# A change to a kernel

A Trainium2 kernel in raw Bass. Each change is traced through the code before it is run; then its result is given, and at the end why.

## The inputs

From the reference program:

~~~python
D_MODEL = 4096
BATCH = 1
SEQ = 256
DEPTH = 1
MLA_HEADS = 16
Q_LORA_RANK = 1024
KV_LORA_RANK = 512
QK_NOPE_DIM = 128
QK_ROPE_DIM = 64
QK_HEAD_DIM = QK_NOPE_DIM + QK_ROPE_DIM
V_HEAD_DIM = 128
MLA_WIDTH = MLA_HEADS * V_HEAD_DIM
ROPE_THETA = 10000.0
Q_BLOCK = 128
DIL_GROUPS = ((128, 1), (512, 4), (2048, 16))
N_DIL_GROUPS = 3
DSWA_HEADS_PER_GROUP = 8
DSWA_HEADS = N_DIL_GROUPS * DSWA_HEADS_PER_GROUP
DSWA_HEAD_DIM = 128
DSWA_QKV_WIDTH = DSWA_HEADS * DSWA_HEAD_DIM
DSWA_WIDTH = DSWA_HEADS_PER_GROUP * DSWA_HEAD_DIM
REL_BUCKETS = 32
REL_MAX_DISTANCE = 1024
DEEPNORM_ALPHA = (2.0 * DEPTH) ** 0.25
DEEPNORM_BETA = (8.0 * DEPTH) ** -0.25
LN_EPS = 1e-5
RMS_EPS = 1e-6
NEG_INF = -1e30
IN_SPLITS = (
    Q_LORA_RANK,
    KV_LORA_RANK + QK_ROPE_DIM,
    DSWA_QKV_WIDTH,
    DSWA_QKV_WIDTH,
    DSWA_QKV_WIDTH,
    MLA_WIDTH,
    DSWA_WIDTH,
    D_MODEL,
    D_MODEL,
)
IN_WIDTH = sum(IN_SPLITS)
DSWA_V_START = IN_OFFSETS[3]
~~~

The reference program's inputs, by name, type and shape:

~~~text
x: float32 [1, 256, 4096]
emb_ln_g: float32 [4096]
emb_ln_b: float32 [4096]
rel_bias: float32 [32, 24]
w_in: float32 [1, 4096, 22080]
q_a_norm_g: float32 [1, 1024]
w_q_b: float32 [1, 1024, 3072]
kv_a_norm_g: float32 [1, 512]
w_kv_b: float32 [1, 512, 4096]
w_o_mla: float32 [1, 2048, 4096]
w_o_dswa: float32 [1, 1024, 4096]
w_out: float32 [1, 4096, 4096]
ln_g: float32 [1, 4096]
ln_b: float32 [1, 4096]
~~~

## The kernel

This version passes the check below. Parts that the changes do not touch are left out, as marked.

~~~python
import numpy as np
from contextlib import ExitStack, contextmanager
import concourse.bass as bass
from concourse import mybir
F32 = mybir.dt.float32
F32R = mybir.dt.float32r
ALU = mybir.AluOpType
ACT = mybir.ActivationFunctionType
AX = mybir.AxisListType
P = 128
D = 4096
SEQ = 256
TT = SEQ // P
# ... lines 14 to 17 left out
GROUPS = ((128, 1), (512, 4), (2048, 16))
NG, GH = len(GROUPS), 8
DS_W = GH * HD
QKV_W = NG * DS_W
# ... lines 22 to 27 left out
COL_DQ = COL_KVA + KV_RANK + ROPE
COL_DK = COL_DQ + QKV_W
COL_DV = COL_DK + QKV_W
COL_GM = COL_DV + QKV_W
COL_GD = COL_GM + MLA_W
COL_RM = COL_GD + DS_W
COL_RD = COL_RM + D
RES, LEN = TT, P
NDR, NDL = 2 * RES - 1, 2 * LEN - 1
ROWLEN = NDR * NDL
PITCH = 768
CW = 512
RING = 4
XPARTS = D // CW
AHEAD = 3
Z_CUTS = (0, 2, 4, 8, 16, 24, 32)
WARM = 3
# ... lines 45 to 53 stand in the diff
def is_seven(g):
    return g % QUADS in SEVEN
def sevens_before(g):
# ... lines 57 to 85 left out
        self.slots, self.kt, self.width, self.side = slots, kt, width, side
# ... lines 87 to 90 left out
def sections():
    def full(col, per, side, w="in"):
        return Chunk(w, col, per, "h", KT // 2, 2, CW, side)
# ... lines 94 to 96 left out
    half = (KV_RANK + ROPE) // 2
    body = []
    for g in range(NG):
# ... lines 100 to 107 stand in the diff
        Section("start", None,
                [full(COL_QA, 0, "hT")]
                + [Chunk("in", COL_KVA + half * n, 0, "h", KT // 2, 2, half, s) for n, s in ((0, "qa0"), (1, "kva0"))]
                + [full(COL_QA + CW, 0, "kva1")]),
        Section("gates", None,
                [full(COL_GM, 0, "qa1")] + [full(COL_GM + CW * n, 0, f"gm{n - 1}") for n in (1, 2, 3)]),
# ... lines 114 to 116 left out
        Section("dq0", None, [full(COL_DQ, 0, "mla_last")]),
# ... lines 118 to 142 left out
def at(i, per, base):
    return base if i is None else i * per + base
# ... lines 145 to 153 left out
    for ci, c in enumerate(section.chunks):
# ... lines 155 to 157 left out
class Steps:
    def __init__(self, engine, sem):
        self.engine, self.sem, self.n, self.i, self.per = engine, sem, 0, None, 0
    def enter(self, i, per):
        self.i, self.per, self.base = i, per, self.n
    def leave(self, turns_):
        if self.i is not None:
            assert self.n - self.base == self.per, (self.sem, self.n - self.base)
            self.n = self.base + self.per * turns_
            self.i = None
    def done(self, ins):
        ins.then_inc(self.sem, 1)
        self.n += 1
    def wait(self):
        self.engine.wait_ge(self.sem, at(self.i, self.per, self.n))
# ... lines 173 to 179 left out
def z_piece_of(k):
    return [n for n, end in enumerate(Z_CUTS[1:]) if k < end][0]
def bias_dmas(head):
    return TT if head < QUAD else 1
def bias_arrivals(head):
    return 16 * sum(bias_dmas(n) for n in range(head + 1) if n % 2 == head % 2)
def program(nc, x, emb_g, emb_b, rel_bias, w_in, qa_g, w_qb, kva_g, w_kvb, w_om, w_od, w_out, ln_g, ln_b, out):
    ident_c = nc.inline_tensor(np.eye(P, dtype=np.float32), name="identity_const").ap()
# ... lines 188 to 194 stand in the diff
        base = (nc.sbuf_base + 31) // 32 * 32
        OPER = base
        RINGS = OPER + 64 * K
        R_A = RINGS + 48 * K
        R_B = R_A + 32 * K
        R_C = R_B + 16 * K
        SMALL = R_C + 32 * K
        def sb(name, at_, shape, dt=F32):
            return nc.alloc_sbuf_tensor_at(name, shape, dt, offset=at_).ap()
# ... lines 204 to 232 left out
        gm_sb = sb("gm_sb", R_C, [P, TT, MLA_W])
        kva_hi = sb("kva_hi", R_C + 16 * K, [P, KV_RANK // P, SEQ], F32R)
        kva_lo = sb("kva_lo", R_C + 20 * K, [P, KV_RANK // P, SEQ], F32R)
        qa_sb = sb("qa_sb", R_C + 24 * K, [P, TT, Q_RANK])
        q_sb = sb("q_sb", R_C + 24 * K, [P, TT, 2, QHD])
        v_sb = sb("v_sb", R_C + 27 * K, [P, TT, 2, HD])
        qn_hi = sb("qn_hi", R_C + 29 * K, [P, 2, SEQ], F32R)
        a_sb = sb("a_sb", R_C, [P, TT, CW])
        dv_sb = sb("dv_sb", R_C + 4 * K, [P, TT, CW])
        dqT = sb("dqT", R_C + 8 * K, [P, QUAD, SEQ])
# ... lines 243 to 248 stand in the diff
        o = SMALL
        ident = sb("ident", o, [P, P])
# ... lines 251 to 256 left out
        m_sb = sb("m_sb", o + 2944, [P, NG, TT * QUAD])
# ... lines 258 to 261 left out
        TAIL = o + 3328
# ... lines 263 to 282 left out
        sig_m = sb("sig_m", TAIL, [P, TT, CW])
        sig_d = sb("sig_d", TAIL + 4 * K, [P, TT, CW])
# ... lines 285 to 290 left out
        acc = [ctx.enter_context(nc.psum_tensor(f"acc{n}", [P, TT, CW], F32)) for n in range(2)]
        BK = [ctx.enter_context(nc.psum_tensor(f"bank{n}", [P, CW], F32)) for n in range(4)]
        bA, bB, bC, bD = BK
        def sem(name):
            return ctx.enter_context(nc.semaphore(name))
        w_loaded = [sem(f"w_loaded{n}") for n in range(RING)]
        w_hi_ready, w_lo_ready, slot_done, acc_free = (sem(n) for n in ("w_hi_ready", "w_lo_ready", "slot_done", "acc_free"))
        x_loaded = [sem(f"x_loaded{n}") for n in range(XPARTS)]
        consts_loaded, bias_in = sem("consts_loaded"), sem("bias_in")
        vector_step, pool_step, sqrt_ready, var_ready = (sem(n) for n in ("vector_step", "pool_step", "sqrt_ready", "var_ready"))
        gains_ps, gains_ready = sem("gains_ps"), sem("gains_ready")
        z_ready, hT_ps, hT_hi, hT_val, hT_lo = (sem(n) for n in ("z_ready", "hT_ps", "hT_hi", "hT_val", "hT_lo"))
        rows_ps, rows_ready, rows_ready2, rows_stored = (sem(n) for n in ("rows_ps", "rows_ready", "rows_ready2", "rows_stored"))
        sumsq_ready, normed, nT_ps, nT_hi, nT_val, nT_lo = (sem(n) for n in ("sumsq_ready", "normed", "nT_ps", "nT_hi", "nT_val", "nT_lo"))
        kpe_roped, kpe_ps, kpe_hi_ready, kpe_lo_ready = (sem(n) for n in ("kpe_roped", "kpe_ps", "kpe_hi_ready", "kpe_lo_ready"))
        gate_sig = sem("gate_sig")
        (q_evac, q_roped, qnT_ps, qpT_ps, knT_ps, qn_hi_ready, qp_hi_ready, kn_hi_ready, qk_lo_ready, scores, negmax, probs_ready,
         probsT_ps, probsT0, probsT1, o_ps, gated_ready, gT_ps, am_hi_ready, am_lo_ready) = (
            sem(n) for n in ("q_evac", "q_roped", "qnT_ps", "qpT_ps", "knT_ps", "qn_hi_ready", "qp_hi_ready", "kn_hi_ready",
                             "qk_lo_ready", "scores", "negmax", "probs_ready", "probsT_ps", "probsT0", "probsT1", "o_ps",
                             "gated_ready", "gT_ps", "am_hi_ready", "am_lo_ready"))
        (dT_ps, dTA_ready, dTB_ready, dscores, dnegmax, dprobs_ready, dprobsT_ps, dprobsT_ready, do_ps, do_ready,
         mdiff_ready, mexp_ready, mix_ready, bT_ps, b_hi_ready, b_lo_ready) = (
# ... lines 314 to 319 stand in the diff
            sem(n) for n in ("r_sig", "merged", "mT_ps", "mTA_ready", "mTB_ready", "m_hi", "m_lo", "h_done",
                             "ln_zeroed", "ln_raw_loaded", "ln_hi", "ln_lo", "last_ps", "last_taken", "shift_ready", "shift_ps",
# ... lines 322 to 330 stand in the diff
        out_rows = out[0].rearrange("(p t) d -> p t d", t=TT)
        weights = {"in": w_in[0], "qb": w_qb[0], "kvb": w_kvb[0], "om": w_om[0], "od": w_od[0], "out": w_out[0]}
# ... lines 333 to 337 left out
        def offsets(t, n):
            return (acc[0][:, 0, :], acc[0][:, 1, :], bA[:, :], bB[:, :], bC[:, :], acc[1][:, 0, :], acc[1][:, 1, :])[(t * LAST_BLOCKS + n) % 7]
# ... lines 340 to 351 left out
        def chunk_index(section, i, ci):
            return at(i, section.per_chunk, section.chunk0 + ci)
        def wait_slot_done(engine, section, i, n):
            engine.wait_ge(slot_done, at(i, section.per_slot, section.slot0 + n + 1))
        def wait_before_rewrite(engine, semaphore, section, i, n):
            if i is not None or section.slot0 + n >= RING:
                engine.wait_ge(semaphore, at(i, section.per_slot, section.slot0 + n - RING + 1))
# ... lines 359 to 368 left out
        def _(sp):
# ... lines 370 to 373 left out
            def quad_loads():
                for g in range(NQ):
# ... lines 376 to 379 left out
                        sp.wait_ge(slot_done, SEC["start"].per_slot - (2 if g == 2 else 0))
                    elif g >= RAWS and is_seven(g - RAWS):
# ... lines 382 to 388 stand in the diff
            for s in SECTIONS:
                if s.name == "gates":
                    quad_loads()
                with turns(nc, sp, s) as i:
                    first = [c.col if i is None else sp.snap(i * c.per + c.col) for c in s.chunks]
                    bare = [m for c, _, j, m in slots_of(s) if i is not None and j == 0 and c.col == 0]
                    for c, ci, j, n in slots_of(s):
                        if n not in bare:
                            wait_before_rewrite(sp, w_lo_ready, s, i, n + 1 if n + 1 in bare else n)
                        if s.name == "gates" and n == 3:
                            sp.wait_ge(quad_done, NQ - 1)
                        rows = weights[c.w][j * c.kt * P:(j + 1) * c.kt * P]
# ... lines 401 to 407 left out
        def _(pe):
            def product(s, i, c, ci, j, n):
                if j == 0 and (i is not None or s.chunk0 + ci >= 2):
                    pe.wait_ge(acc_free, at(i, s.per_chunk, s.chunk0 + ci - 1))
                pe.wait_ge(w_lo_ready, at(i, s.per_slot, s.slot0 + n + 1))
# ... lines 413 to 429 left out
            def direct_quad(p, q):
# ... lines 431 to 434 left out
                for i in range(2):
                    for t in range(TT):
                        if q == 0 and p:
                            if i == 0 and t == 0:
                                pe.wait_ge(p1_out, p)
# ... lines 440 to 530 left out
            def norm_pair(src, b, event):
                bank = BK[event % 2]
# ... lines 533 to 539 left out
            def mla_side(step, unit1, head1, chunks):
                if step == 1:
                    pe.wait_ge(q_roped, unit1)
                    pe.wait_ge(acc_free, chunks)
# ... lines 544 to 574 left out
                elif step == 6:
                    for hh, ready in ((0, probsT0), (1, probsT1)):
                        pe.wait_ge(ready, unit1)
                        for t in range(TT):
                            for kt in range(TT):
                                ins = pe.matmul(bD[:, (2 * hh + t) * HD:(2 * hh + t + 1) * HD], probsT[:, hh, kt, tok(t)],
                                                v_sb[:, kt, hh, :], start=kt == 0, stop=kt == TT - 1)
                    ins.then_inc(o_ps, 1)
                elif step == 7:
                    pe.wait_ge(gated_ready, unit1)
                    for hh in range(2):
# ... lines 586 to 606 stand in the diff
                            pe.wait_ge(dTB_ready, at(i, 2 * NG, 2 * g + 2))
                        for t in range(TT):
# ... lines 609 to 625 stand in the diff
                                ins = pe.matmul(bD[:, (h % 2) * SEQ + t * P:(h % 2) * SEQ + (t + 1) * P],
                                                dprobsT[:, kt * SEQ + t * P:kt * SEQ + (t + 1) * P], v,
                                                start=kt == 0, stop=kt == kw // P - 1)
                        ins.then_inc(do_ps, 1)
            def side(s, i, c, ci, j):
# ... lines 631 to 644 left out
                elif c.side == "qa1":
                    if j == 6:
                        pe.wait_ge(normed, 2)
                        pe.wait_ge(c_done, 4 * PAIRS)
# ... lines 649 to 651 left out
                    pe.wait_ge(kpe_lo_ready, 1)
                elif c.side in ("mla", "mla_kv", "mla_last"):
# ... lines 654 to 663 stand in the diff
                    if j == 8:
                        pe.wait_ge(mix_ready, at(i, 1, 1))
                    for hh in range(2):
                        for t in range(TT):
                            ins = pe.transpose(BK[j - 8][:, hh * SEQ + t * P:hh * SEQ + (t + 1) * P],
                                               o_sb[:, 0, t, 2 * (j - 8) + hh, :], ident)
                    ins.then_inc(bT_ps, 1)
                elif c.side in ("yd", "yd6", "yd_last") and j in (2, 3):
                    if j == 2:
                        pe.wait_ge(merged, at(i, 1, 1 if i is not None else 7 if c.side == "yd6" else 8))
# ... lines 674 to 680 left out
            pe.transpose(bD[:, 0:NV], vecs[:, :], ident[0:NV, 0:NV]).then_inc(gains_ps, 1)
# ... lines 682 to 684 left out
            for s in SECTIONS:
                if s.name == "gates":
                    column_pairs()
                with turns(nc, pe, s) as i:
                    for c, ci, j, n in slots_of(s):
# ... lines 690 to 698 left out
                        if c.left == "b" and j == 0:
                            pe.wait_ge(b_lo_ready, GH // 2)
# ... lines 701 to 708 left out
            def shift_to_rows(t):
                pe.wait_ge(shift_ready, t + 1)
                pe.transpose(bD[0:ROWS, tok(t)], shift_cols[:, t, 0:ROWS], ident).then_inc(shift_ps, 1)
# ... lines 712 to 730 left out
        def _(act):
# ... lines 732 to 736 left out
            def split_hi(s, i, c, n):
                act.wait_ge(w_loaded[n % RING], at(i, s.per_slot // RING * 16, ((s.slot0 + n) // RING + 1) * 16))
                wait_before_rewrite(act, slot_done, s, i, n)
                w = c.kt * c.width
                act.activation(w_hi[:, n % RING, 0:w], w_raw[:, n % RING, 0:w], ACT.Copy).then_inc(w_hi_ready, 1)
# ... lines 742 to 758 left out
            def t_high(n):
                act.wait_ge(t_made, n + 1)
                act.activation(t_hi[:, n, :, :], t_val[:, :, :], ACT.Copy).then_inc(t_hi_ready, 1)
            def quad_high(g):
                r, h = g % RAWS, g % HIS
                if g >= HIS:
                    act.wait_ge(quad_done, g - HIS + 1)
# ... lines 766 to 773 left out
                act.activation(q_hi[h][:, 0:4, :], q_raw[r][:, :, :], ACT.Copy).then_inc(q_hi_ready, 1)
                if is_seven(g):
                    act.activation(q_hi[h][:, 4:7, :], q_sum[sevens_before(g) % 2][:, :, :], ACT.Copy).then_inc(q_hi_ready, 1)
            def first_product_out(p):
# ... lines 778 to 784 stand in the diff
                    act.wait_ge(c_done, 4 * p + n)
                    act.activation(c, c, ACT.Sigmoid).then_inc(c_gated, 1)
            def column_pairs():
                for g in range(NQ):
                    p, q = g // QUADS, g % QUADS
# ... lines 790 to 796 stand in the diff
                for n in range(AHEAD):
                    split_hi(SEC["gates"], None, SEC["gates"].chunks[0], n)
                gate_pair(PAIRS - 1)
# ... lines 800 to 807 left out
            def mla_side(step, u1, h1, amd):
                if step == 1:
                    act.wait_ge(qnT_ps, u1)
                    act.activation(qn_hi[:, :, :].rearrange("p a b -> p (a b)"), bA[:, :], ACT.Copy).then_inc(qn_hi_ready, 1)
# ... lines 812 to 817 left out
                    act.activation(kn_hi[:, :, :].rearrange("p a b -> p (a b)"), bB[:, :], ACT.Copy).then_inc(kn_hi_ready, 1)
                elif step == 3:
                    for hh, bank in ((0, bD), (1, bA)):
                        act.wait_ge(negmax, h1 + hh)
                        for t in range(TT):
                            c = 2 * hh + t
                            ins = act.activation(probs[:, hh, t, :], bank[:, t * SEQ:(t + 1) * SEQ], ACT.Exp,
                                                 bias=stat[:, 8 + c:9 + c], scale=MLA_SCALE, accum_out=stat[:, 12 + c:13 + c])
                        ins.then_inc(probs_ready, 1)
                elif step == 5:
                    act.wait_ge(probsT_ps, h1 + 1)
                    act.activation(probsT[:, 1, :, :].rearrange("p a b -> p (a b)"), bC[:, :], ACT.Copy).then_inc(probsT1, 1)
                elif step == 7:
                    act.wait_ge(gT_ps, u1)
# ... lines 832 to 847 stand in the diff
            def side(s, i, c, ci, j, n):
                if (c.side, j) in T_STEPS:
# ... lines 850 to 853 left out
                elif c.side == "qa0" and j == 2:
                    act.wait_ge(rows_ps, 1)
                    half = (ROWLEN + 1) // 2
                    act.activation(rowsb[:, 0:half], bA[0:NG * GH, 0:half], ACT.Copy).then_inc(rows_ready, 1)
                elif c.side == "kva1":
                    if j == 1:
                        act.wait_ge(acc_free, 3)
# ... lines 861 to 865 left out
                    if j == 8:
                        act.wait_ge(kpe_ps, 1)
                        act.activation(kpeT[0:ROPE, :], bC[0:ROPE, 0:SEQ], ACT.Copy).then_inc(kpe_hi_ready, 1)
                elif c.side == "qa1":
                    if j == 1:
                        act.wait_ge(acc_free, 4)
# ... lines 872 to 875 left out
                        norm_val(2 * KT, j - 6, j - 4)
                elif c.side[:2] == "gm" and j == 0 and c.side != "gm3_kv":
# ... lines 878 to 884 stand in the diff
                    step = j + 4 if c.side == "mla_kv" else j
# ... lines 886 to 897 stand in the diff
                    if j == 0:
                        wait_slot_done(act, s, i, n - 1)
                        act.activation(gate_sb[:, :, :], acc[(s.chunk0 + ci - 1) % 2][:, :, :], ACT.Sigmoid).then_inc(gate_sig, 1)
                    if j == 1:
                        act.wait_ge(mdiff_ready, at(i, 1, 1))
                        act.activation(wgt[:, :, :], wgt[:, :, :], ACT.Exp).then_inc(mexp_ready, 1)
                    if j in (8, 9):
                        act.wait_ge(bT_ps, at(i, 2, j - 7))
                        act.activation(b_hi[:, bass.ds(i * QUAD + 2 * (j - 8), 2), :], BK[j - 8][:, :].rearrange("p (a b) -> p a b", a=2),
                                       ACT.Copy).then_inc(b_hi_ready, 1)
# ... lines 908 to 911 left out
                elif c.side == "rd_split" and 1 <= j:
# ... lines 913 to 915 left out
                    for b in (2 * (j - 1), 2 * (j - 1) + 1):
                        act.activation(oper_hi[:, 2 * b:2 * b + 2, :], mT[:, 2 * b:2 * b + 2, :], ACT.Copy).then_inc(m_hi, 1)
                elif c.side in ("yd", "yd6") and j == 2:
                    act.wait_ge(mT_ps, at(i, 2, 1 if i is not None else 13))
                    act.activation(mT[:, bass.ds(i * 4, 2) if i is not None else slice(24, 26), :], bA[:, :].rearrange("p (a b) -> p a b", a=2), ACT.Copy).then_inc(mTA_ready, 1)
                elif c.side == "yd_last":
                    if j in (2, 3):
                        act.wait_ge(mT_ps, 14 + j - 1)
                        k = 28 + 2 * (j - 2)
                        act.activation(oper_hi[:, k:k + 2, :], BK[j - 2][:, :].rearrange("p (a b) -> p a b", a=2), ACT.Copy).then_inc(m_hi, 1)
                elif c.side == "fin6" and j in (6, 8, 10, 12):
                    cols = slice((j - 6) // 2 * D // 4, ((j - 6) // 2 + 1) * D // 4)
                    act.wait_ge(ln_raw_loaded, 64)
                    act.activation(ln_rows_sb[:, cols], ln_raw[:, cols], ACT.Copy).then_inc(ln_hi, 1)
            act.wait_ge(gains_ps, 1)
            act.activation(gains[:, :], bD[:, 0:NV], ACT.Copy).then_inc(gains_ready, 1)
# ... lines 932 to 942 left out
            act.dma_start(relb[BUCKETS:BUCKETS + NG, :], group_c).then_inc(bias_in, 16)
# ... lines 944 to 962 left out
        def _(dve):
# ... lines 964 to 995 left out
            def evacuate(s, i, n, pieces):
                wait_slot_done(dve, s, i, n - 1)
                for dst, src in pieces:
                    ins = dve.tensor_copy(dst, src)
                ins.then_inc(acc_free, 1)
# ... lines 1001 to 1098 left out
            def silu(dst, src, sigmoids):
                dve.wait_ge(gate_sig, sigmoids)
                dve.tensor_tensor(dst, dst, src, ALU.mult).then_inc(acc_free, 1)
            def mla_side(step, unit1, head1, gate, am_h, am_l):
# ... lines 1103 to 1118 left out
                elif step == 5:
                    dve.wait_ge(probsT_ps, head1)
                    dve.tensor_copy(probsT[:, 0, :, :].rearrange("p a b -> p (a b)"), bB[:, :]).then_inc(probsT0, 1)
# ... lines 1122 to 1136 left out
            def evacuate_q(s, i, n):
# ... lines 1138 to 1142 left out
                ins.then_inc(acc_free, 1)
            def evacuate_kv(s, i, n):
# ... lines 1145 to 1147 left out
                    dve.tensor_copy(k_sb[:, t], a[:, t, :, 0])
                    ins = dve.tensor_copy(v_sb[:, t], a[:, t, :, 1])
# ... lines 1150 to 1166 stand in the diff
                        if g == 0:
                            b = bias_sb[:, h % 2, :].rearrange("p (t k) -> p t k", t=TT)[:, :, ::-1]
                        else:
                            b = bias_sb[:, h % 2, P - 1::-1].rearrange("p (a k) -> p a k", a=1).broadcast_to([P, TT, P])
                        steps.done(dve.scalar_tensor_tensor(
                            out=y, in0=BK[h % 2][:, 0:TT * kw].rearrange("p (t k) -> p t k", t=TT),
# ... lines 1173 to 1178 left out
            def side(s, i, c, ci, j, n):
                prev = acc[(s.chunk0 + ci - 1) % 2]
# ... lines 1181 to 1206 left out
                elif c.side == "qa0":
                    if j == 0:
                        evacuate(s, i, n, [(qa_sb[:, :, 0:CW], prev[:, :, :])])
                    if j == 2:
                        half = (ROWLEN + 1) // 2
                        dve.wait_ge(rows_ps, 1)
                        dve.tensor_copy(rowsb[:, half:ROWLEN], bB[0:NG * GH, 0:ROWLEN - half]).then_inc(rows_ready2, 1)
# ... lines 1214 to 1225 left out
                elif c.side in ("mla", "mla_kv", "mla_last"):
# ... lines 1227 to 1229 left out
                    unit = i if i is not None else MLA_HEADS // 2 - (1 if c.side == "mla_last" else 2)
                    cols = lambda first, w: bass.ds(i * 2 * w + first, w) if i is not None \
                        else slice(unit * 2 * w + first, unit * 2 * w + first + w)
                    heads = bass.ds(i * 2, 2) if i is not None else slice(2 * unit, 2 * unit + 2)
                    mla_side(step, unit + 1, unit * 2 + 1, lambda t, hh: gm_sb[:, t, cols(hh * HD, HD)],
# ... lines 1235 to 1252 stand in the diff
                elif c.side in ("rm", "rd_split"):
                    if j == 0:
                        dve.wait_ge(r_sig, 1 if c.side == "rm" else 2)
                        dve.sem_inc(acc_free, 1)
# ... lines 1257 to 1261 left out
                            dve.tensor_tensor(oper_lo[:, 2 * b:2 * b + 2, :], mT[:, 2 * b:2 * b + 2, :],
                                              oper_hi[:, 2 * b:2 * b + 2, :].bitcast(F32), ALU.subtract).then_inc(m_lo, 1)
# ... lines 1264 to 1276 stand in the diff
                    if c.side in ("yd", "yd6") and j == 3:
                        dve.wait_ge(mT_ps, at(i, 2, 2 if i is not None else 14))
                        dve.tensor_copy(mT[:, bass.ds(i * 4 + 2, 2) if i is not None else slice(26, 28), :], bB[:, :].rearrange("p (a b) -> p a b", a=2)).then_inc(mTB_ready, 1)
                    if c.side == "yd_last" and j in (2, 3):
                        k = 28 + 2 * (j - 2)
                        dve.wait_ge(m_hi, 13 + j)
                        dve.tensor_tensor(oper_lo[:, k:k + 2, :], BK[j - 2][:, :].rearrange("p (a b) -> p a b", a=2),
# ... lines 1284 to 1303 left out
            def rows_again(i, block0, t):
                cols = bass.ds(i * (2 * CW) + block0 * CW, CW) if i is not None else slice(block0 * CW, (block0 + 1) * CW)
                g, b = emb_rows[block0 % 2][:, 0, :], emb_rows[block0 % 2][:, 1, :]
                if t == 0:
                    dve.wait_ge(x_again[block0 % 2], at(i, 16, 16 * (block0 // 2 + 1)))
                    dve.wait_ge(emb_loaded[block0 % 2], at(i, 32, 32 * (block0 // 2 + 1)))
# ... lines 1310 to 1317 left out
            def residual(s, i, n, block0, prev):
                dve.wait_ge(slot_done, at(i, s.per_slot, s.slot0 + n))
                blocks = SEC["out"].per_chunk
                dve.wait_ge(h_done, at(i, blocks, block0 + 1))
                cols = bass.ds(i * (blocks * CW) + block0 * CW, CW) if i is not None else slice(block0 * CW, (block0 + 1) * CW)
                y = resid[:, :, cols]
                dve.scalar_tensor_tensor(out=y, in0=y, scalar=ALPHA, in1=prev[:, :, :], op0=ALU.mult,
                                         op1=ALU.add).then_inc(acc_free, 1)
                dve.wait_ge(acc_free, at(i, blocks, SEC["out0"].chunk0 + block0 + 1))
# ... lines 1327 to 1468 left out
        def _(pool):
# ... lines 1470 to 1484 left out
            def load_bias(quad, head):
                g, h = head // QUAD, head % QUAD
                b = head % 2
                first = (g * GH + quad * QUAD + h) * PITCH
                n_before = quad * NG * QUAD + head
                if n_before >= 2:
                    pool.wait_ge(dnegmax, n_before - 1)
                for t in range(TT if g == 0 else 1):
                    n = TT if g == 0 else 1
                    dst = bias_sb[:, b, t * SEQ:t * SEQ + n * P].rearrange("p (u k) -> p u k", u=n)
                    off = ROWLEN - 1 - ((n - t) * NDL + 2 * (LEN - 1))
                    src = bass.AP(tensor=bias_rows_d.tensor, offset=first + off, ap=[[1, P], [NDL, n], [1, P]])
                    pool.dma_start(dst, src).then_inc(bias_loaded[b], 16)
            pool.wait_ge(rows_ready, 1)
            pool.wait_ge(rows_ready2, 1)
            pool.wait_ge(bias_in, 64)
            pool.dma_start(bias_rows_d[:, 0:ROWLEN], rowsb[:, 0:ROWLEN]).then_inc(rows_stored, 16)
# ... lines 1502 to 1511 stand in the diff
                def one(i):
                    pool.wait_ge(acc_free, at(i, 2, chunks0))
                    rotate(q_sb[:, :, :, NOPE:QHD], qrope, q_roped, shape)
                if turns_ is None:
                    one(None)
                else:
                    with pool.Fori(0, turns_) as i:
                        steps.enter(i, POOL_STEPS["mla"])
# ... lines 1520 to 1537 stand in the diff
            pool.wait_ge(mT_ps, D // (2 * P))
            pool.memset(ln_raw[:, :], 0.0).then_inc(ln_zeroed, 1)
            for n in range(D // CW):
# ... lines 1541 to 1545 left out
                for row, vec in enumerate((emb_g, emb_b)):
# ... lines 1547 to 1555 left out
def kernel(x, emb_ln_g, emb_ln_b, rel_bias, w_in, q_a_norm_g, w_q_b, kv_a_norm_g, w_kv_b, w_o_mla, w_o_dswa, w_out,
# ... lines 1557 to 1564 left out
    for name, value in given.items():
        a = np.ascontiguousarray(value)
        arrays[f"in_{name}"] = a
        args.append(nc.dram_tensor(f"in_{name}", a.shape, mybir.dt.from_np(a.dtype), kind="ExternalInput").ap())
# ... lines 1569 to 1571 left out
~~~

## The check

Each version is built for the chip and then run in the instruction-level simulator with its race detector on. The run must end, and the outputs must be finite and agree with the reference within bounds. A version can fail by a data race, a semaphore race, a deadlock, NaN or inf, wrong values, a read of memory that it has not written, or a refusal by the build. The simulator fills memory that was never written with NaN and refuses most reads of bytes that still belong to an earlier tile.

## Change 1, to the kernel above

~~~diff
--- before.py
+++ after.py
@@ -45,9 +45,11 @@
 KT = D // P
 QUAD = CW // HD
 UNIT_Q = 2 * QHD
-PAIRS = 7
+KV_PAIRS, GATE_PAIRS = 6, 7
+PAIRS = KV_PAIRS + GATE_PAIRS
 QUADS = KT // 2
-PAIR_COL = COL_RM + CW
+PAIR_COLS = [COL_DK + 2 * CW * n for n in range(KV_PAIRS)] + [COL_RM + CW + 2 * CW * n for n in range(GATE_PAIRS)]
+K_BLOCK, V_BLOCK, RM_BLOCK, RD_BLOCK = 0, KV_PAIRS, 2 * KV_PAIRS, 2 * KV_PAIRS + GATE_PAIRS
 SEVEN = tuple(range(2, QUADS - 1, 2))
 NQ = PAIRS * QUADS
 RAWS, HIS = 4, 3
@@ -100,8 +102,6 @@
         c = g * DS_W
         if g:
             body.append(full(COL_DQ + c, CW, f"att{g - 1}"))
-        body.append(full(COL_DK + c, CW, f"qT{g}"))
-        body.append(full(COL_DV + c, CW, f"kT{g}"))
     body.append(full(COL_GD, CW, f"att{NG - 1}"))
     body.append(full(COL_DQ + CW, COL_RM - (COL_DQ + CW), "mix"))
     out = [
@@ -188,7 +188,7 @@
     rope_c = nc.inline_tensor(rope_table(), name="rope_const").ap()
     bucket_c = nc.inline_tensor(bucket_table(), name="bucket_const").ap()
     group_c = nc.inline_tensor(np.repeat(np.eye(NG, dtype=np.float32), GH, axis=1), name="group_const").ap()
-    gates_d = nc.dram_tensor("merge_gates", (2 * PAIRS, P, TT, CW), F32).ap()
+    blocks_d = nc.dram_tensor("pair_blocks", (2 * PAIRS, P, TT, CW), F32).ap()
     bias_rows_d = nc.dram_tensor("bias_rows", (NG * GH, PITCH), F32).ap()
     with ExitStack() as ctx:
         K = 1024
@@ -243,6 +243,7 @@
         dkT = sb("dkT", R_C + 12 * K, [P, QUAD, SEQ])
         o_sb = sb("o_sb", R_C + 16 * K, [P, NG, TT, QUAD, HD])
         gate_sb = sb("gate_sb", R_C + 28 * K, [P, TT, CW])
+        dk_sb = sb("dk_sb", R_C + 28 * K, [P, TT, CW])
         mT = sb("mT", R_C, [P, KT, SEQ])
         ln_raw = sb("ln_raw", R_C, [ROWS, D])
         ln_rows_sb = sb("ln_rows_sb", R_C + 16 * K, [ROWS, D], F32R)
@@ -314,6 +315,7 @@
             sem(n) for n in ("dT_ps", "dTA_ready", "dTB_ready", "dscores", "dnegmax", "dprobs_ready", "dprobsT_ps",
                              "dprobsT_ready", "do_ps", "do_ready", "mdiff_ready", "mexp_ready", "mix_ready", "bT_ps",
                              "b_hi_ready", "b_lo_ready"))
+        dk_loaded, dv_loaded = sem("dk_loaded"), sem("dv_loaded")
         bias_loaded = [sem(f"bias_loaded{n}") for n in range(2)]
         (r_sig, merged, mT_ps, mTA_ready, mTB_ready, m_hi, m_lo, h_done, ln_zeroed, ln_raw_loaded, ln_hi, ln_lo,
          last_ps, last_taken, shift_ready, shift_ps, shift_rows_ready, offsets_ps, y_done, stored) = (
@@ -322,9 +324,9 @@
                              "shift_rows_ready", "offsets_ps", "y_done", "stored"))
         q_loaded = [sem(f"q_loaded{n}") for n in range(RAWS)]
         (t_step, t_made, t_hi_ready, t_lo_ready, sum_step, sums_ready, q_hi_ready, q_lo_ready, quad_done, p1_out, u_done, c_done,
-         c_gated, gates_stored, fourth_stored, raw_free, sig_m_loaded, sig_d_loaded) = (
+         c_gated, blocks_stored, fourth_stored, raw_free, sig_m_loaded, sig_d_loaded) = (
             sem(n) for n in ("t_step", "t_made", "t_hi_ready", "t_lo_ready", "sum_step", "sums_ready", "q_hi_ready", "q_lo_ready",
-                             "quad_done", "p1_out", "u_done", "c_done", "c_gated", "gates_stored", "fourth_stored", "raw_free",
+                             "quad_done", "p1_out", "u_done", "c_done", "c_gated", "blocks_stored", "fourth_stored", "raw_free",
                              "sig_m_loaded", "sig_d_loaded"))
         emb_loaded, x_again, ln_g_loaded = ([sem(f"{name}{n}") for n in range(2)] for name in ("emb_loaded", "x_again", "ln_g_loaded"))
         x_rows = x[0].rearrange("(p t) d -> p t d", t=TT)
@@ -382,7 +384,7 @@
                         sp.wait_ge(raw_free, sevens_before(g - RAWS) + 1)
                     elif g >= RAWS:
                         sp.wait_ge(quad_done, g - RAWS + 1)
-                    rows = w_in[0][2 * q * P:(2 * q + 2) * P, PAIR_COL + p * 2 * CW:PAIR_COL + (p + 1) * 2 * CW]
+                    rows = w_in[0][2 * q * P:(2 * q + 2) * P, PAIR_COLS[p]:PAIR_COLS[p] + 2 * CW]
                     sp.dma_start(q_raw[g % RAWS].rearrange("p (a i) n -> p a (i n)", a=2),
                                  rows.rearrange("(a p) n -> p a n", p=P)).then_inc(q_loaded[g % RAWS], 16)
                 sp.wait_ge(quad_done, NQ - 2)
@@ -586,21 +588,23 @@
                         for t in range(TT):
                             ins = pe.transpose(bA[:, hh * SEQ + t * P:hh * SEQ + (t + 1) * P], gated[:, t, hh, :], ident)
                     ins.then_inc(gT_ps, 1)
-            def heads_T(src, i, j, free):
-                if j in (1, 2):
-                    if j == 1:
-                        pe.wait_ge(acc_free, free)
+            def heads_T(g, i, free):
+                pe.wait_ge(acc_free, free)
+                pe.wait_ge(dk_loaded, at(i, 16 * NG, 16 * (g + 1)))
+                for n, (src, bank) in enumerate(((dk_sb, bA), (dk_sb, bB), (a_sb, bC), (a_sb, bD))):
                     for hh in range(2):
                         for t in range(TT):
-                            h = 2 * (j - 1) + hh
-                            ins = pe.transpose(BK[j - 1][:, hh * SEQ + t * P:hh * SEQ + (t + 1) * P],
+                            h = 2 * (n % 2) + hh
+                            ins = pe.transpose(bank[:, hh * SEQ + t * P:hh * SEQ + (t + 1) * P],
                                                src[:, t, h * HD:(h + 1) * HD], ident)
                     ins.then_inc(dT_ps, 1)
             def att(g, i, j, free):
                 kw = SEQ if g == 0 else P
                 head = lambda h: at(i, NG * QUAD, g * QUAD + h)
+                if j == 1:
+                    heads_T(g, i, free)
                 for h in range(QUAD):
-                    if j == 3 * h + 1:
+                    if j == 3 * h + 3:
                         bank = BK[h % 2]
                         if h == 0:
                             pe.wait_ge(dTA_ready, at(i, 2 * NG, 2 * g + 2))
@@ -609,17 +613,17 @@
                             keys = dkT[:, h, :] if g == 0 else dkT[:, h, tok(t)]
                             ins = pe.matmul(bank[:, t * kw:(t + 1) * kw], dqT[:, h, tok(t)], keys, start=True, stop=True)
                         ins.then_inc(dscores, 1)
-                    if j == 3 * h + 3:
+                    if j == 3 * h + 5:
                         pe.wait_ge(dprobs_ready, head(h) + 1)
                         for t in range(TT):
                             for kt in range(kw // P):
                                 ins = pe.transpose(bC[:, kt * SEQ + t * P:kt * SEQ + (t + 1) * P],
                                                    dprobs[:, t * kw + kt * P:t * kw + (kt + 1) * P], ident)
                         ins.then_inc(dprobsT_ps, 1)
-                    if j == 3 * h + 4:
+                    if j == 3 * h + 6:
                         pe.wait_ge(dprobsT_ready, head(h) + 1)
                         if h == 0:
-                            pe.wait_ge(acc_free, free)
+                            pe.wait_ge(dv_loaded, at(i, 16 * NG, 16 * (g + 1)))
                         for t in range(TT):
                             for kt in range(kw // P):
                                 v = dv_sb[:, kt if g == 0 else t, h * HD:(h + 1) * HD]
@@ -654,10 +658,6 @@
                     step = j + 4 if c.side == "mla_kv" else j
                     unit = i if i is not None else MLA_HEADS // 2 - (1 if c.side == "mla_last" else 2)
                     mla_side(step, unit + 1, unit * 2 + 1, unit * 2 + SEC["mla"].chunk0)
-                elif c.side[:2] in ("qT", "kT"):
-                    if c.side[0] == "k" and j == 1:
-                        pe.wait_ge(dTA_ready, at(i, 2 * NG, 2 * int(c.side[2]) + 1))
-                    heads_T(a_sb, i, j, chunk_index(s, i, ci))
                 elif c.side[:3] == "att":
                     att(int(c.side[3]), i, j, chunk_index(s, i, ci))
                 elif c.side == "mix" and j in (8, 9):
@@ -778,7 +778,7 @@
                 act.wait_ge(quad_done, p * QUADS + QUADS - 1)
                 if p:
                     act.wait_ge(fourth_stored, 16 * p)
-                    act.wait_ge(gates_stored, 32 * p)
+                    act.wait_ge(blocks_stored, 32 * p)
                 act.activation(c_sb[0], mixed_banks(p)[0], ACT.Copy).then_inc(p1_out, 1)
             def gate_pair(p):
                 for n, c in ((1, c_sb[3]), (2, c_sb[2]), (4, c_first[:, :, :])):
@@ -790,7 +790,7 @@
                     if p and q == 1:
                         first_product_out(p - 1)
                     quad_high(g)
-                    if p and q == 2:
+                    if p > KV_PAIRS and q == 2:
                         gate_pair(p - 1)
                 first_product_out(PAIRS - 1)
                 act.wait_ge(quad_done, NQ - 1)
@@ -832,16 +832,20 @@
                     act.activation(amd, bA[:, :].rearrange("p (a b) -> p a b", a=2), ACT.Copy).then_inc(am_hi_ready, 1)
             def att(g, i, j):
                 kw = SEQ if g == 0 else P
+                if j == 2:
+                    for n, (dst, bank) in enumerate(((dkT, bA), (dqT, bC))):
+                        act.wait_ge(dT_ps, at(i, 4 * NG, 4 * g + 2 * n + 1))
+                        act.activation(dst[:, 0:2, :], bank[:, :].rearrange("p (a b) -> p a b", a=2), ACT.Copy).then_inc(dTA_ready, 1)
                 for h in range(QUAD):
                     n1 = at(i, NG * QUAD, g * QUAD + h + 1)
-                    if j == 3 * h + 1:
+                    if j == 3 * h + 3:
                         act.wait_ge(dnegmax, n1)
                         for t in range(TT):
                             ins = act.activation(dprobs[:, t * kw:(t + 1) * kw], s_sb[:, t * kw:(t + 1) * kw], ACT.Exp,
                                                  bias=stat[:, 8 + t:9 + t],
                                                  accum_out=den_sb[:, g, t * QUAD + h:t * QUAD + h + 1])
                         ins.then_inc(dprobs_ready, 1)
-                    if j == 3 * h + 3:
+                    if j == 3 * h + 5:
                         act.wait_ge(dprobsT_ps, n1)
                         w = kw // P * SEQ
                         act.activation(dprobsT[:, 0:w], bC[:, 0:w], ACT.Copy).then_inc(dprobsT_ready, 1)
@@ -878,7 +882,7 @@
                     wait_slot_done(act, s, i, n - 1)
                     k = int(c.side[2])
                     if k == 0:
-                        act.wait_ge(gates_stored, 32 * PAIRS)
+                        act.wait_ge(blocks_stored, 32 * PAIRS)
                     act.activation(gm_sb[:, :, k * CW:(k + 1) * CW], acc[(s.chunk0 + ci - 1) % 2][:, :, :],
                                    ACT.Sigmoid).then_inc(gate_sig, 1)
                 elif c.side in ("mla", "mla_kv", "mla_last"):
@@ -886,12 +890,6 @@
                     unit = i if i is not None else MLA_HEADS // 2 - (1 if c.side == "mla_last" else 2)
                     heads = bass.ds(unit * 2, 2) if i is not None else slice(2 * unit, 2 * unit + 2)
                     mla_side(step, unit + 1, unit * 2 + 1, am_hi[:, heads, :])
-                elif c.side[:2] in ("qT", "kT") and j == 1:
-                    g = int(c.side[2])
-                    e = 2 * g + (c.side[0] == "k")
-                    dst = dqT if c.side[0] == "q" else dkT
-                    act.wait_ge(dT_ps, at(i, 4 * NG, 2 * e + 1))
-                    act.activation(dst[:, 0:2, :], bA[:, :].rearrange("p (a b) -> p a b", a=2), ACT.Copy).then_inc(dTA_ready, 1)
                 elif c.side[:3] == "att":
                     att(int(c.side[3]), i, j)
                 elif c.side == "mix":
@@ -1150,17 +1148,21 @@
                 ins.then_inc(acc_free, 1)
             def att(g, s, i, j):
                 kw = SEQ if g == 0 else P
+                if j == 2:
+                    for n, (dst, bank) in enumerate(((dkT, bB), (dqT, bD))):
+                        dve.wait_ge(dT_ps, at(i, 4 * NG, 4 * g + 2 * n + 2))
+                        dve.tensor_copy(dst[:, 2:4, :], bank[:, :].rearrange("p (a b) -> p a b", a=2)).then_inc(dTB_ready, 1)
                 for h in range(QUAD):
                     head = g * QUAD + h
                     n1 = at(i, NG * QUAD, head + 1)
-                    if j == 3 * h + 4:
+                    if j == 3 * h + 6:
                         dve.wait_ge(do_ps, n1)
                         dve.tensor_copy(o_sb[:, g, :, h, :], bD[:, (h % 2) * SEQ:(h % 2 + 1) * SEQ].rearrange(
                             "p (t d) -> p t d", t=TT)).then_inc(do_ready, 1)
                 for h in range(QUAD):
                     head = g * QUAD + h
                     n1 = at(i, NG * QUAD, head + 1)
-                    if j == 3 * h + 1:
+                    if j == 3 * h + 3:
                         dve.wait_ge(dscores, n1)
                         dve.wait_ge(bias_loaded[head % 2], at(i, bias_arrivals(NG * QUAD - 2 + head % 2), bias_arrivals(head)))
                         y = s_sb[:, 0:TT * kw].rearrange("p (t k) -> p t k", t=TT)
@@ -1235,18 +1237,9 @@
                              am_hi[:, heads, :], am_lo[:, heads, :])
                     if j == 1 and c.side == "mla_kv":
                         evacuate_q(s, i, n - 1)
-                elif c.side[:2] in ("qT", "kT"):
-                    g = int(c.side[2])
-                    e = 2 * g + (c.side[0] == "k")
+                elif c.side[:3] == "att":
                     if j == 0:
                         evacuate(s, i, n, [(a_sb, prev[:, :, :])])
-                    if j == 2:
-                        dst = dqT if c.side[0] == "q" else dkT
-                        dve.wait_ge(dT_ps, at(i, 4 * NG, 2 * e + 2))
-                        dve.tensor_copy(dst[:, 2:4, :], bB[:, :].rearrange("p (a b) -> p a b", a=2)).then_inc(dTB_ready, 1)
-                elif c.side[:3] == "att":
-                    if j == 0:
-                        evacuate(s, i, n, [(dv_sb, prev[:, :, :])])
                     att(int(c.side[3]), s, i, j)
                 elif c.side == "mix":
                     merge_groups(s, i, j, prev)
@@ -1264,13 +1257,13 @@
                 elif c.side == "ym" and j == 0:
                     wait_slot_done(dve, s, i, n - 1)
                     if s.name != "merge0":
-                        dve.wait_ge(sig_m_loaded, at(i, 16, 16 if i is not None else 16 * PAIRS))
+                        dve.wait_ge(sig_m_loaded, at(i, 16, 16 if i is not None else 16 * GATE_PAIRS))
                     dve.tensor_tensor(ym, prev[:, :, :], sig_m, ALU.mult).then_inc(acc_free, 1)
                 elif c.side in ("yd", "yd6", "yd_last"):
                     if j == 0:
                         wait_slot_done(dve, s, i, n - 1)
                         if c.side != "yd_last":
-                            dve.wait_ge(sig_d_loaded, at(i, 16, 16 if i is not None else 16 * PAIRS))
+                            dve.wait_ge(sig_d_loaded, at(i, 16, 16 if i is not None else 16 * GATE_PAIRS))
                         dve.tensor_tensor(sig_d, prev[:, :, :], sig_d, ALU.mult).then_inc(acc_free, 1)
                         dve.wait_ge(acc_free, free1)
                         dve.tensor_tensor(ym, ym, sig_d, ALU.add).then_inc(merged, 1)
@@ -1502,10 +1495,13 @@
             pool.wait_ge(normed, 1)
             rotate(kva_sb[:, :, KV_RANK:KV_RANK + ROPE], ropet, kpe_roped, None)
             for p in range(PAIRS):
-                dst = gates_d[2 * p:2 * p + 2].rearrange("i p t n -> p i t n")
+                dst = blocks_d[2 * p:2 * p + 2].rearrange("i p t n -> p i t n")
                 for n, (piece, c) in enumerate(((dst[:, 1, 1, :], c_sb[3]), (dst[:, 1, 0, :], c_sb[2]), (dst[:, 0, :, :], c_first[:, :, :]))):
-                    pool.wait_ge(c_gated, 3 * p + n + 1)
-                    pool.dma_start(piece, c).then_inc(gates_stored if n else fourth_stored, 16)
+                    if p < KV_PAIRS:
+                        pool.wait_ge(c_done, 4 * p + (1, 2, 4)[n])
+                    else:
+                        pool.wait_ge(c_gated, 3 * (p - KV_PAIRS) + n + 1)
+                    pool.dma_start(piece, c).then_inc(blocks_stored if n else fourth_stored, 16)
             pool.wait_ge(rows_stored, 16)
             shape = [P, TT, 2, ROPE]
             for n, (turns_, chunks0) in enumerate(((None, SEC["unit0"].chunk0 + 1), (6, SEC["mla"].chunk0 + 1), (None, SEC["mla7"].chunk0 + 1))):
@@ -1520,18 +1516,30 @@
                         one(i)
                     steps.leave(turns_)
             pool.wait_ge(am_lo_ready, MLA_HEADS // 2)
-            for quad in range(GH // QUAD):
-                for head in range(NG * QUAD):
-                    load_bias(quad, head)
+            pool.wait_ge(fourth_stored, 16 * PAIRS)
+            pool.wait_ge(blocks_stored, 32 * PAIRS)
+            units = [(quad, g) for quad in range(GH // QUAD) for g in range(NG)]
+            for u, (quad, g) in enumerate(units):
+                for h in range(QUAD):
+                    load_bias(quad, g * QUAD + h)
+                    if h == 1:
+                        if u:
+                            pool.wait_ge(do_ps, QUAD * u)
+                        pool.dma_start(dv_sb[:, :, :], blocks_d[V_BLOCK + 2 * g + quad]).then_inc(dv_loaded, 16)
+                    if h == 1 and g == 0:
+                        if quad:
+                            pool.wait_ge(mix_ready, quad)
+                        pool.dma_start(dk_sb[:, :, :], blocks_d[K_BLOCK + quad]).then_inc(dk_loaded, 16)
+                    if h == 2 and g + 1 < NG:
+                        pool.wait_ge(dT_ps, 4 * u + 2)
+                        pool.dma_start(dk_sb[:, :, :], blocks_d[K_BLOCK + 2 * (g + 1) + quad]).then_inc(dk_loaded, 16)
             pool.wait_ge(mix_ready, GH // QUAD)
-            pool.wait_ge(fourth_stored, 16 * PAIRS)
-            pool.wait_ge(gates_stored, 32 * PAIRS)
-            for n in range(PAIRS):
+            for n in range(GATE_PAIRS):
                 if n:
                     pool.wait_ge(merged, n)
-                pool.dma_start(sig_d[:, :, :], gates_d[PAIRS + n]).then_inc(sig_d_loaded, 16)
+                pool.dma_start(sig_d[:, :, :], blocks_d[RD_BLOCK + n]).then_inc(sig_d_loaded, 16)
                 pool.wait_ge(acc_free, SEC["merge0"].chunk0 + 2 * n + 1)
-                pool.dma_start(sig_m[:, :, :], gates_d[n]).then_inc(sig_m_loaded, 16)
+                pool.dma_start(sig_m[:, :, :], blocks_d[RM_BLOCK + n]).then_inc(sig_m_loaded, 16)
             first = SEC["out0"].slot0
             pool.wait_ge(m_lo, KT // 2 - 2)
             pool.wait_ge(merged, D // CW)
~~~

### Trace

1. Hunks in order.
 - Constants: `PAIRS` becomes 13, with `PAIR_COLS` and the four block bases.
 - `sections()`: the `qT{g}` and `kT{g}` chunks go.
 - `gates_d` becomes `blocks_d`, with 26 blocks.
 - `dk_sb` is placed at R_C+28K, the address of `gate_sb`.
 - Semaphores `dk_loaded` and `dv_loaded` are added; `gates_stored` is renamed.
 - SP: the column source of the pair loads.
 - PE: `heads_T` moves into `att` at j=1, using bA to bD; the head steps shift by 2; `dv_loaded` is awaited.
 - ACT: `blocks_stored`; `gate_pair` only for p > 6; copies of bA and bC at j=2.
 - DVE: copies of bB and bD at j=2; `a_sb` is evacuated in `att`; the sigmoid totals use `GATE_PAIRS`.
 - Pool: stores wait on `c_done` for pairs 0 to 5; loads of `dv_sb` and `dk_sb`; block bases for the gates.

2. Column arithmetic. Each pair covers 1024 columns, which is `DS_W`. Pairs 0-2 cover K, pairs 3-5 cover V because `COL_DV = COL_DK + QKV_W`. K block 2g+quad starts at COL_DK + g*1024 + quad*512, the column of the removed chunk. V is the same from block 6. Gate pairs start at block 12: RM blocks 1-7 are 12..18, and RD blocks 0-6 are 19..25. `RD_BLOCK` is 12+7 = 19, and the last read is 25, inside 26. Closed.

3. Chunk order. Section dq0 computes DQ group 0 under `mla_last`. The body is DQ group 1 (att0), DQ group 2 (att1), GD (att2), then the mix chunk. `prev` is thus dq0, dq1, dq2 and GD. The mix chunk at i=0 computes COL_DQ+CW, quad 1's first query block, and at i=1 COL_RM. There are 4 chunks per turn, where 10 stood, so the parity of `acc[(s.chunk0 + ci - 1) % 2]` holds. There are 64 slots per turn, a multiple of RING=4. `acc_free` rises once per chunk: three evacuations and one `silu`. Closed.

4. Pair phase. Does anything starve on `c_gated`? ACT calls `gate_pair(p - 1)` for p=7..12, and `gate_pair(12)` after the loop: pairs 6..12, three increments each. Pool waits `3 * (p - KV_PAIRS) + n + 1`, so 1..3 for p=6 and 19..21 for p=12. These match. For p<6 the pieces wait `c_done` 4p+1, 4p+2, 4p+4, for c_sb[3], c_sb[2], c_first: the thresholds and buffers of `gate_pair`, which overwrote those buffers in place at those counts, so a later DVE read of an unfinished value there is excluded by the earlier version's own correctness. The DVE lines of this phase are left out; no printed line besides Pool waits on `c_gated`.

5. Can pair p+1 overwrite c buffers during a store? `first_product_out(p)` waits `fourth_stored` 16p and `blocks_stored` 32p before `p1_out`. For p=1 that is 16 and 32, all of pair 0's stores; for p=12, 192 and 384. The wait no longer has ACT's sigmoid before it, but for pairs 0-5 ACT does not write the finished pieces. The DVE side of the handover sits in left-out lines. Shared increments stay exact: each threshold equals everything issued for earlier pairs. The bank choice `mixed_banks(p)` is left out; 13 and 7 are both odd, and NQ%3 is 1 for both 112 and 208, NQ%4 is 0 for both.

6. Before DRAM is reread, Pool waits `fourth_stored` 208 and `blocks_stored` 416. Every block of `blocks_d` was stored, so no unwritten DRAM is read.

7. Are the first writes to `dv_sb` (R_C+4K..8K) and `dk_sb` (R_C+28K..32K) safe? They overlap `gm_sb` and, at 28K, `q_sb`, `v_sb`, `qn_hi`. Pool has passed `am_lo_ready` 8. That chain is o_ps, gated_ready, gT_ps, am_hi_ready, am_lo_ready of the last unit, after PE's reads of `v_sb` and `qn_hi` and DVE's reads of `gm_sb`. Both destinations are SBUF, with no PSUM operand on Pool.

8. Pool walk, u=0: bias heads 0 and 1, dv, dk, with no wait on attention. Head 2 waits `dnegmax` 1, which needs score 0, which needs `dk_loaded` 16 and bias 0: both issued. Then `dT_ps` 2 and dk for group 1; head 3 waits `dnegmax` 2. u=1: heads 4 and 5 wait `dnegmax` 3 and 4, then `do_ps` 4, which needs only dv of u=0. Score 4 has its bias and dk already. u=3: heads 12 and 13 wait 11 and 12, then `do_ps` 12, then `mix_ready` 1, all produced by turn 0. u=5: `do_ps` 20, then dv; at h=2 no dk load. No cycle.

9. Reuse of the loaded buffers. dk for unit u+1 waits `dT_ps` 4u+2: four increments per unit, the first two after the `dk_sb` transposes. For u=4 that is 18, matching 12+4+2 on PE at i=1, g=1. PE waits `dk_loaded` 16(u+1) before incrementing, so only one dk DMA is in flight. `dv_sb` is reloaded after `do_ps` 4u, the fourth head's product of the previous unit; PE waits `dv_loaded` at h=0. The Trainium skill's warning that two in-flight DMAs sharing a semaphore can satisfy a wait early therefore does not bite.

10. `dk_sb` against `gate_sb`. ACT writes `gate_sb` at mix j=0. It has earlier waited `dT_ps` 11 for group 2, past the count 10 at which the `dk_sb` reads end. The next dk load waits `mix_ready` 1. The merge lines are left out, but PE transposes `o_sb[:, 0, ...]` on `mix_ready` at mix j=8, so the gated result is complete by then.

11. PSUM. At att j=1 PE writes bA..bD. Who still reads them? bD: DVE's copy of head 3 falls at j=15, the last slot (16 slots). PE does not wait `do_ready`, but waits `acc_free, free`, incremented by DVE's evacuation at the next j=0, issued after that copy. The Trainium skill gives VectorE a strict FIFO queue, and that the next operation starts only after the pipe empties, unless not held; the evacuation also waits on the previous chunk's last slot. The score chain for heads 1-3 rests on this same DVE order. bC: PE waited `dprobsT_ready` for head 3 at j=15. bA and bB: the score reads precede `dprobs_ready`, awaited at j=14. On the first turn bA's `am_hi` read precedes `am_lo`; on the second the `b_hi` and `b_lo` reads precede the evacuation, DVE's subtraction needing `b_hi`.

12. Then at j=3 PE rewrites bA after `dTA_ready` 2g+2 and `dTB_ready` 2g+2: ACT has copied bA and bC, DVE bB and bD. Each engine copies its own banks, so there is no bank conflict between them. `dkT` heads 0,1 and 2,3 come from `dk_sb`, `dqT` from `a_sb`, agreeing with `h = 2 * (n % 2) + hh`.

13. `a_sb` is rewritten at the next j=0 by DVE, which waited `dT_ps` 4g+4 at j=2: all PE reads of `a_sb` done. `dqT` and `dkT` are rewritten after a `dT_ps` that PE raises after its old scores, matmuls completing in program order per the Trainium skill. Closed.

14. Tail. `sig_d_loaded` and `sig_m_loaded` totals are 16*7 and Pool issues seven loads of each; only seven gate pairs exist. Space: `dk_sb` reuses an address, so SBUF does not grow.

15. Weighing. No printed line yields a fault. The riskiest new access is the bD transpose at j=1 following the late head-3 copy, closed by `pe.wait_ge(acc_free, free)`; next is the dk load over `gate_sb`, closed by `pool.wait_ge(mix_ready, quad)`. What remains is the left-out DVE pair code, whose waits cannot be checked. The forecast is that it passes.

Verdict before the run: it passes the check (chance of passing: 82 in 100).

### Result

The version passed the check. It also gave the right result on a Trainium2 chip.

## Why change 1 passed

A near version deadlocked:

~~~text
DeadlockException: Deadlock detected!
simulate(): machine quiescent with 14 timeline(s) still parked — deadlock:
  Core 0: PL waits for DVE, DVE waits for PL.
  The program has branches, so an instruction said to be still to come may never run.
  Core 0: PL is stuck at I-19185 (DMACopy, kernel.py:1536): mix_ready (Sem176) is 0 and must be >= 1. DVE I-18138 (TensorTensor, kernel.py:1364) would add 1, but comes 71 instructions after I-18012, where DVE is stuck.
[cut]
~~~

From that version to this one:

~~~diff
--- before.py
+++ after.py
@@ -1526,13 +1526,12 @@
                         if u:
                             pool.wait_ge(do_ps, QUAD * u)
-                        else:
-                            pool.dma_start(dk_sb[:, :, :], blocks_d[K_BLOCK + 2 * g + quad]).then_inc(dk_loaded, 16)
                         pool.dma_start(dv_sb[:, :, :], blocks_d[V_BLOCK + 2 * g + quad]).then_inc(dv_loaded, 16)
-                    if h == 2 and u + 1 < len(units):
-                        quad_, g_ = units[u + 1]
+                    if h == 1 and g == 0:
+                        if quad:
+                            pool.wait_ge(mix_ready, quad)
+                        pool.dma_start(dk_sb[:, :, :], blocks_d[K_BLOCK + quad]).then_inc(dk_loaded, 16)
+                    if h == 2 and g + 1 < NG:
                         pool.wait_ge(dT_ps, 4 * u + 2)
-                        if g_ == 0:
-                            pool.wait_ge(mix_ready, quad_)
-                        pool.dma_start(dk_sb[:, :, :], blocks_d[K_BLOCK + 2 * g_ + quad_]).then_inc(dk_loaded, 16)
+                        pool.dma_start(dk_sb[:, :, :], blocks_d[K_BLOCK + 2 * (g + 1) + quad]).then_inc(dk_loaded, 16)
             pool.wait_ge(mix_ready, GH // QUAD)
             for n in range(GATE_PAIRS):
~~~

The easiest place to break was the load of `dk_sb` for the second half. It must wait for the first half's merge, because `gate_sb` shares those bytes. Pool also issues the bias loads that the merge depends on, in program order.

The near version put `if g_ == 0: pool.wait_ge(mix_ready, quad_)` at `h == 2` of unit 2, before `load_bias` of head 11. The merge needs head 11's scores, and DVE waits for their bias in `dve.wait_ge(bias_loaded[head % 2], ...)`. The message shows Pool stuck on `mix_ready` at 0 and DVE stuck at I-18012, 71 instructions before I-18138, which would raise it. It says that DVE waits for Pool, without naming the semaphore; by the code, the load that DVE must still have from Pool before the merge is head 11's bias.

The passing version waits under `if h == 1 and g == 0:`, at unit 3. By then heads 8 to 11 have their biases, and so do 12 and 13. The earlier waits there are `dnegmax` 11 and 12 and `do_ps` 12, all reached by the first half alone. Units 1 and 2 get `dk_sb` after `dT_ps` 2 and 6, which need no later bias.

The rule comes from the code and message: a queue must not wait for a result that needs a load standing later on that queue.

The trace in hindsight. The forecast was right. Step 8 decided it, placing `mix_ready` 1 after heads 12 and 13; but it skipped unit 2, so head 11's bias, which waits only for `dnegmax` 10, was not traced, and "all produced by turn 0" stood in for it.

Step 7 is false in "at 28K, `q_sb`": `q_sb` takes 3 KiB from R_C+24K and ends at 27K. `qa_sb`, 24K to 32K, does overlap and was missed. Step 8's "needs only dv of u=0" leaves out dk and the biases of heads 0 to 3, all issued by then. Step 9's "dk for unit u+1 waits `dT_ps` 4u+2" does not hold for unit 3, whose load waits for `mix_ready` 1 instead.

Steps 4, 5, 10 and 11 rested partly on left-out DVE lines. The check and the correct chip run settle their doubts for this version's output.

To carry over. When loads are added to a queue that also feeds a computation, list for each new wait the loads still behind it on that queue, and check that the awaited result needs none of them.
